# A change to a kernel

A Trainium2 kernel in Tile. Each change is traced through the code before it is run; then its result is given, and at the end why.

## The inputs

From the reference program:

~~~python
D_MODEL = 1024
BATCH = 1
SEQ = 256
DEPTH = 2
CHUNK = 64
N_A = DEPTH // 2
N_B = DEPTH - N_A
RET_HEADS = 4
RET_QK_DIM = D_MODEL // RET_HEADS
RET_V_DIM = 2 * D_MODEL // RET_HEADS
ROPE_BASE = 10000.0
FOX_HEADS = 16
FOX_HEAD_DIM = D_MODEL // FOX_HEADS
Q_BLOCK = 128
FORGET_BIAS = 3.0
D_FF = 2816
N_EXPERTS = 8
TOP_K = 2
D_FF_EXPERT = 3584
N_DENSE = (DEPTH + 1) // 2
N_MOE = DEPTH // 2
EPS = 1e-6
kernel_name = "yoco_retention_fox_moe_trunk"
_drawn_inputs = setup_inputs
def setup_inputs(seed: int = 0) -> dict:
    key = jax.random.key(seed)
    ks = jax.random.split(key, 32)
    D = D_MODEL
    f32 = jnp.float32
    def nrm(k, shape):
        return jax.random.normal(k, shape, f32)
    def w(k, shape, fan_in, scale=1.0):
        return nrm(k, shape) * (scale * fan_in ** -0.5)
    return {
        "x": nrm(ks[0], (BATCH, SEQ, D)),
        "c": nrm(ks[1], (BATCH, D)),
        "ada_w": w(ks[2], (DEPTH, D, 6 * D), D, 0.5),
        "ada_b": 0.02 * nrm(ks[3], (DEPTH, 6 * D)),
        "norm_g": 1.0 + 0.01 * nrm(ks[4], (DEPTH, 2, D)),
        "ret_w_in": w(ks[5], (N_A, D, 6 * D), D),
        "ret_w_o": w(ks[6], (N_A, 2 * D, D), 2 * D),
        "kv_ada_w": w(ks[7], (D, 2 * D), D, 0.5),
        "kv_ada_b": 0.02 * nrm(ks[8], (2 * D,)),
        "kv_norm_g": 1.0 + 0.01 * nrm(ks[9], (D,)),
        "fox_w_kv": w(ks[10], (D, 2 * D), D),
        "fox_w_f": w(ks[11], (D, FOX_HEADS), D),
        "fox_b_f": FORGET_BIAS + 0.1 * nrm(ks[12], (FOX_HEADS,)),
        "fox_w_qg": w(ks[13], (N_B, D, 2 * D), D),
        "fox_w_o": w(ks[14], (N_B, D, D), D),
        "ffn_w_gate": w(ks[15], (N_DENSE, D, D_FF), D),
        "ffn_w_up": w(ks[16], (N_DENSE, D, D_FF), D),
        "ffn_w_down": w(ks[17], (N_DENSE, D_FF, D), D_FF),
        "router_w": w(ks[18], (N_MOE, D, N_EXPERTS), D),
        "router_b": 0.01 * nrm(ks[19], (N_MOE, N_EXPERTS)),
        "moe_w_gate": w(ks[20], (N_MOE, N_EXPERTS, D, D_FF_EXPERT), D),
        "moe_w_up": w(ks[21], (N_MOE, N_EXPERTS, D, D_FF_EXPERT), D),
        "moe_w_down": w(ks[22], (N_MOE, N_EXPERTS, D_FF_EXPERT, D), D_FF_EXPERT),
        "final_ada_w": w(ks[23], (D, 2 * D), D, 0.5),
        "final_ada_b": 0.02 * nrm(ks[24], (2 * D,)),
        "final_norm_g": 1.0 + 0.01 * nrm(ks[25], (D,)),
    }
def setup_inputs(seed=0):
    import zlib
    import numpy as np
    out = dict(_drawn_inputs(seed))
    spreads = {}
    factors = {'norm_g': 4.051,
     'kv_ada_b': 7.619,
     'kv_norm_g': 8.0,
     'fox_w_f': 3.667,
     'fox_b_f': 8.0,
     'router_b': 4.41,
     'final_norm_g': 34.59,
     'final_ada_b': 2.995}
    for name, (base, spread) in spreads.items():
        noise = np.random.default_rng([zlib.crc32(name.encode()), seed]).standard_normal(out[name].shape)
        drawn = base * np.exp(spread * noise) if base else spread * noise
        out[name] = __import__('jax').numpy.asarray(drawn.astype(out[name].dtype))
    for name, factor in factors.items():
        out[name] = (out[name] * factor).astype(out[name].dtype)
    return out
~~~

## The kernel

This version passes the check below. Parts that the changes do not touch are left out, as marked.

~~~python
from contextlib import ExitStack
from functools import partial
import numpy as np
import concourse.bass as bass
import concourse.tile as tile
from concourse import mybir
from concourse._compat import with_exitstack
F32 = mybir.dt.float32
F32R = mybir.dt.float32r
I32 = mybir.dt.int32
AF = mybir.ActivationFunctionType
OP = mybir.AluOpType
AX = mybir.AxisListType
PSUM = bass.MemoryType.PSUM
D, S, KT, TT = 1024, 256, 8, 2
EPS = 1e-6
RH, CHUNK = 4, 64
FH = 16
DFF, NE, DFE = 2816, 8, 3584
NEG = -1e30
def constants():
    f = np.float32
    half = 128
# ... lines 24 to 41 left out
def trunk(ctx: ExitStack, tc: tile.TileContext, x, c, ada_w, ada_b, norm_g, ret_w_in, ret_w_o,
# ... lines 43 to 46 left out
    mm, vec, act = nc.tensor.matmul, nc.vector, nc.scalar
    def pool(name, bufs=1, **kw):
        return tc.tile_pool(name=name, bufs=bufs, reuse_waits="tile", **kw)
    keep = ctx.enter_context(pool("keep"))
    ps = ctx.enter_context(pool("ps", space=PSUM))
    wp = ctx.enter_context(pool("wp"))
    BANKS = {"mm": 4, "at": 4}
    def bank(shape, name="pm", tag="mm"):
        return ps.tile(shape, F32, tag=tag, bufs=BANKS[tag], name=name)
    def row_bcast(src, offset, n):
        return bass.AP(tensor=src.tensor, offset=src.offset + offset, ap=[[0, 128], [1, n]])
    def rearr(src, offset, pitch, kt, n):
        return bass.AP(tensor=src.tensor, offset=src.offset + offset,
                       ap=[[pitch, 128], [128 * pitch, kt], [1, n]])
    class Ring:
        def __init__(self, tag, dtype, n):
            self.tag, self.dtype, self.n = tag, dtype, 0
            self.base, self.more, self.phase = [(wp, n)], [], None
        def extend(self, p, n, phase):
            self.more, self.phase, self.n = [(p, n)], phase, 0
        def size(self, phase):
            return sum(k for _, k in self.slots(phase))
        def slots(self, phase):
            return (self.more if phase is not None and phase == self.phase else []) + self.base
        def tile(self, shape, phase=None):
            slots = self.slots(phase)
            i = self.n % sum(k for _, k in slots)
            self.n += 1
            for p, k in slots:
                if i < k:
                    return p.tile(shape, self.dtype, tag=self.tag, bufs=k, name=self.tag)
                i -= k
    NR, NW = 4, 6
    rawr, hir, lor = Ring("raw", F32, NR), Ring("whi", F32R, NW), Ring("wlo", F32R, NW)
    class Stream:
        def __init__(self):
            self.items, self.loaded, self.used, self.h = [], 0, 0, 0
            self.raws, self.made = {}, []
        def load(self, upto):
            while self.loaded < min(upto, len(self.items)):
                it = self.items[self.loaded]
                raw = rawr.tile(it["shape"], it.get("phase"))
                nc.sync.dma_start(raw, it["src"])
                self.raws[self.loaded] = raw
                self.loaded += 1
        def step(self, later):
# ... lines 93 to 109 left out
            else:
                hi = hir.tile(hs, it["phase"])
                act.copy(hi, part)
                lo = lor.tile(hs, it["phase"])
# ... lines 114 to 118 left out
        def done(self):
            del self.raws[self.used]
            self.used += 1
        def fill(self, spare=2, steps=3):
            later = []
            while self.used < len(self.items) and steps > 0:
                it = self.items[self.used]
                held = sum(lo is not None for _, lo in self.made)
                if "use" not in it and held >= hir.size(it["phase"]) - spare:
                    break
                self.step(later)
                steps -= 1
            return later
        def half(self, fill=True):
            while not self.made:
                self.start()
            w = self.made.pop(0)
            later = self.fill() if fill else []
            tick()
            for f in later:
                f()
            return w
        def start(self):
            later = []
            self.step(later)
            for f in later:
                f()
    stream = Stream()
    side, queue = [], []
    def tick():
        for g in side[::-1]:
            if next(g, "end") == "end":
                side.remove(g)
        if queue:
            g = queue.pop(0)
            if next(g, "end") != "end":
                side.append(g)
    def flush():
        while side or queue:
            tick()
    def split(hi, lo, src):
        act.copy(hi, src)
        vec.tensor_tensor(lo, src, hi.bitcast(F32), op=OP.subtract)
    p1 = ctx.enter_context(ExitStack())
    np1 = p1.enter_context(pool("np1"))
    rpool = lambda name, bufs=1: pool(name, bufs, side="right")
    order = ctx.enter_context(ExitStack())
    order.enter_context(tc.manual_schedule())
    xin_pool = ctx.enter_context(ExitStack())
    xp = xin_pool.enter_context(rpool("xp"))
    crow = xp.tile([8, 128], F32, name="crow")
    nc.sync.dma_start(crow, c.rearrange("b (k p) -> (b k) p", p=128))
    cm = keep.tile([128, 904], F32, name="cm")
    nc.sync.dma_start(cm[:, :256], misc[:, :256])
    ident, ones, tri, stri, iota = (cm[:, i * 128:(i + 1) * 128] for i in range(5))
    fmask, prio = cm[:, 640:896], cm[:, 896:904]
    xt = xp.tile([128, TT, D], F32, name="xt")
    nc.sync.dma_start(xt, x.rearrange("b (t p) d -> p (b t) d", p=128))
    invd = keep.tile([128, 1], F32, name="invd")
    vec.memset(invd, 1.0 / D)
    epsc = keep.tile([128, 1], F32, name="epsc")
    vec.memset(epsc, EPS)
    csil = keep.tile([128, KT], F32, name="csil")
    vcol = keep.tile([128, 152], F32, name="vcol")
    ng = lambda i: vcol[:, 112 + i * 8:120 + i * 8]
    kvg = vcol[:, 144:152]
    hT = np1.tile([128, KT, S], F32, name="hT")
    wf = keep.tile([128, KT, FH], F32, name="wf")
    bf = keep.tile([128, FH], F32, name="bf")
    rw = keep.tile([128, KT, NE], F32, name="rw")
    rb_ = keep.tile([NE, 1], F32, name="rb_")
    cols, rowp, early_rows = {}, [], []
    def ada_add(acc, raw, kt, kt0=0):
        if kt == kt0:
            vec.tensor_scalar(acc, raw[:, kt % 2, :], csil[:, kt:kt + 1], None, op0=OP.mult)
        else:
            vec.scalar_tensor_tensor(acc, raw[:, kt % 2, :], csil[:, kt:kt + 1], acc, op0=OP.mult, op1=OP.add)
    def ada_acc():
        return np1.tile([128, D], F32, tag="adaacc", bufs=4, name="adaacc")
    def ada_col(acc, key, bias):
        yield
        pc = bank([128, 8], name="pc", tag="at")
        for i in range(8):
            mm(pc[:, i:i + 1], acc[:, i * 128:(i + 1) * 128], ones[:, 0:1], start=True, stop=True)
        yield
        t = keep.tile([128, 8], F32, name=f"ada_{key}")
        vec.tensor_tensor(t, pc, bias, op=OP.add)
        cols[key] = t
    def ada_row(acc, key, off, plus, times):
        t = keep.tile([128, D], F32, name=key)
        off_t = rowp[0].tile([128, D], F32, tag="rowb", name="rowb")
# ... lines 210 to 212 left out
        for n in range(2):
            sl = slice(n * 512, (n + 1) * 512)
            pr = bank([128, 512], name="pr", tag="at")
            mm(pr, ones, acc[:, n * 512:(n + 1) * 512], start=True, stop=True)
            vec.scalar_tensor_tensor(t[:, sl], pr, plus, off_t[:, sl], op0=OP.add, op1=OP.add)
        if times is not None:
            g = rowp[0].tile([128, D], F32, tag="rowb", name="rowg")
# ... lines 220 to 225 left out
    ONPE, EARLY, MID = (0, 2), 5, 4
    def col_sum(m, block, v, start, stop):
        if start and m % 4 == 0:
            pcs.append(bank([128, 4], name="pc", tag="at"))
        mm(pcs[m // 4][:, m % 4:m % 4 + 1], block, v, start=start and m % 4 == 0, stop=stop, skip_group_check=True)
    def first_items(name):
        src, off, pitch, _ = ada_src(0, name)
        acc = first[name] = ada_acc()
        on_pe = ONPE if name == "sh1" else ()
        def use(raw, kt):
            if kt in on_pe:
                for m in range(8):
                    col_sum(m, raw[:, kt % 2, m * 128:(m + 1) * 128], csil[:, kt:kt + 1], kt == on_pe[0], False)
                return
            if name == "sc1" or kt < KT - 2:
                ada_add(acc, raw, kt, 1 if 0 in on_pe else 0)
                return
            sl = slice(kt % 2 * 512, kt % 2 * 512 + 512)
            for k in range(2):
                vec.scalar_tensor_tensor(acc[:, sl], raw[:, k, sl], csil[:, KT - 2 + k:KT - 1 + k], acc[:, sl],
                                         op0=OP.mult, op1=OP.add)
        return [dict(src=rearr(src, off + s * 256 * pitch, pitch, 2, D), shape=[128, 2, D],
                     use=lambda raw, k, s=s: use(raw, 2 * s + k)) for s in range(4)]
    ADA = ("sh1", "sc1", "g1", "sh2", "sc2", "g2")
    def ada_src(l, name):
        i = ADA.index(name)
        return ada_w, l * D * 6 * D + i * D, 6 * D, vcol[:, l * 48 + i * 8:l * 48 + i * 8 + 8]
    kept = []
    def gap():
        if kept:
            g = kept.pop(0)
            next(g)
            next(g)
            queue.insert(0, g)
    def ada_items(src, offset, pitch, finish, keep_back=False, rows=False):
        hold = {}
        def use(raw, kt):
# ... lines 263 to 265 left out
            if kt == KT - 1:
                def late():
                    yield
                    yield
                    yield from finish(hold["acc"])
                if rows and not rowp:
                    early_rows.append(finish(hold["acc"]))
                elif keep_back:
                    kept.append(finish(hold["acc"]))
                else:
                    side.append(late())
        return [dict(src=rearr(src, offset + s * 256 * pitch, pitch, 2, D), shape=[128, 2, D],
                     use=lambda raw, k, s=s: use(raw, 2 * s + k)) for s in range(4)]
    def ada_cols(l, name, keep_back=False):
        src, off, pitch, bias = ada_src(l, name)
        return ada_items(src, off, pitch, lambda acc: ada_col(acc, f"{name}_{l}", bias), keep_back)
    def kv_cols(i, key, keep_back=False):
        return ada_items(kv_ada_w, i * D, 2 * D,
                         lambda acc: ada_col(acc, key, vcol[:, 96 + i * 8:104 + i * 8]), keep_back)
    def rows(src, off, pitch, key, bias, plus, times):
        return ada_items(src, off, pitch, lambda acc: ada_row(acc, key, bias, plus, times), rows=True)
    def gain(key, g, name):
        t = keep.tile([128, KT], F32, name=name)
        vec.scalar_tensor_tensor(t, cols[key], 1.0, g, op0=OP.add, op1=OP.mult)
        return t
    K8, K4, K2 = ([128, KT, 256], "n"), ([128, 4, 512], "k"), ([128, 2, D], "n")
    def want(src, offset, pitch, kind, phase=None, native=False):
        shape, by = kind
        return [dict(src=rearr(src, offset, pitch, shape[1], shape[2]), shape=shape, by=by, phase=phase,
                     native=native)]
    def want4(src, offset, pitch, phase=None):
        return sum((want(src, offset + hf * 512 * pitch, pitch, K4, phase) for hf in range(2)), [])
    def mixed(weights, others, lo, hi):
        res, done = [], 0
        for i, w in enumerate(weights):
            res.append(w)
            upto = min(len(others), max(0, -(-len(others) * (i + 1 - lo) // max(1, hi - lo))))
            res += others[done:upto]
            done = max(done, upto)
        return res + others[done:]
    NJ, EJ = DFF // 256, DFE // 512
    PLAIN = ()
    MORE = (4, 1)
    SPREAD = (3, 74)
    KEEP = (False,)
# ... lines 311 to 329 left out
    for j in range(4):
        wx += want(fox_w_o, j * 256 * D, D, K2)
    stream.items += first_items("sc1") + first_items("sh1")
    stream.items.insert(7, wr.pop(0))
    stream.items += mixed(
        wr + wf_ + wx,
        ada_cols(0, "g1") + ada_cols(0, "sh2") + ada_cols(0, "sc2") + ada_cols(0, "g2", True)
# ... lines 337 to 342 left out
    for i in range(NE * EJ + 1):
        if i < NE * EJ:
            e, j = divmod(i, EJ)
            stream.items += want4(moe_w_gate, e * D * DFE + j * 512, DFE, "moe")
            stream.items += want4(moe_w_up, e * D * DFE + j * 512, DFE, "moe")
        if i:
            for hf in range(2):
                stream.items += want(moe_w_down, ((i - 1) * 512 + hf * 256) * D, D, K2, "moe",
                                     (i - 1) % EJ in PLAIN)
    def rsqrt(p, v, shape, name):
        iv = p.tile(shape, I32, name=name + "i", tag="rs_i", bufs=2)
        y = p.tile(shape, F32, name=name + "y", tag="rs_y", bufs=2)
        t = p.tile(shape, F32, name=name + "t", tag="rs_t", bufs=2)
        vec.tensor_scalar(iv, v.bitcast(I32), 1, None, op0=OP.logical_shift_right)
        vec.tensor_scalar(iv, iv, -1.0, 1597463007.0, op0=OP.mult, op1=OP.add)
        g = iv.bitcast(F32)
        for _ in range(3):
# ... lines 360 to 364 left out
    def newton(r, u, v):
        vec.reciprocal(r, v)
        vec.tensor_tensor(u, u, r, op=OP.mult)
        vec.tensor_tensor(u, u, r, op=OP.mult)
        vec.scalar_tensor_tensor(r, u, 1.5, r, op0=OP.add, op1=OP.mult)
    class Norm:
        def __init__(self, p):
            self.p, self.sq, self.n = p, [], 0
            self.st = bank([128, TT], name="st", tag="at")
            self.v = p.tile([128, TT], F32, name="nv")
            act.activation(self.v[:, 0:1], epsc, AF.Sqrt)
        def square(self, kt):
            sq = self.p.tile([128, S], F32, tag="mt", bufs=8, name="sq")
            act.activation(sq, hT[:, kt, :], AF.Square)
            self.sq.append(sq)
        def sum(self, upto=KT):
            while self.n < min(upto, len(self.sq)):
                for t in range(TT):
                    mm(self.st[:, t:t + 1], self.sq[self.n][:, t * 128:(t + 1) * 128], invd,
                       start=(self.n == 0 and t == 0), stop=(self.n == KT - 1), skip_group_check=True)
                self.n += 1
        def finish(self, fillers=(gap, gap)):
# ... lines 387 to 391 left out
            r = p.tile([128, TT], F32, name="nr")
            u = p.tile([128, TT], F32, name="nu")
            vec.tensor_scalar(u, self.st, EPS, -0.5, op0=OP.add, op1=OP.mult)
            newton(r, u, v)
            dg = p.tile([128, TT, 128], F32, name="dg")
            for t in range(TT):
                vec.tensor_scalar(dg[:, t, :], ident, r[:, t:t + 1], None, op0=OP.mult)
            self.rb = bank([128, S], name="rb", tag="at")
            mm(self.rb, ones, dg.rearrange("p t k -> p (t k)"), start=True, stop=True)
            fillers[1]()
        def modulate(self, g, sh, hi, lo=None):
            ts = []
            for kt in range(KT):
                t = self.p.tile([128, S], F32, tag="mt", bufs=8, name="mt")
                ts.append(t)
                vec.scalar_tensor_tensor(t, hT[:, kt, :], g[:, kt:kt + 1], self.rb, op0=OP.mult, op1=OP.mult)
            yield
            for kt, t in enumerate(ts):
                act.activation(hi[:, kt, :], t, AF.Identity, bias=sh[:, kt:kt + 1])
            if lo is not None:
                for kt, t in enumerate(ts):
                    vec.scalar_tensor_tensor(lo[:, kt, :], t, sh[:, kt:kt + 1], hi[:, kt, :].bitcast(F32),
                                             op0=OP.add, op1=OP.subtract)
                    yield
    def run(gen):
        for _ in gen:
            pass
    PASSES = ((0, 0), (1, 0), (0, 1))
    def proj_b(dst, xs, first=False):
        if first:
            w = [stream.half(), stream.half()]
            for i, (a, b) in enumerate(PASSES):
                for kt in range(KT):
                    for j in range(2):
                        mm(dst[:, j, :], w[j][a][:, kt, :], xs[b][:, kt, :], start=(kt + i + j == 0),
                           stop=(i == 2 and kt == KT - 1), skip_group_check=True)
            return
        for j in range(2):
            w = stream.half()
            for i, (a, b) in enumerate(PASSES):
                for kt in range(KT):
                    mm(dst[:, j, :], w[a][:, kt, :], xs[b][:, kt, :],
                       start=(kt == 0 and i == 0), stop=(kt == KT - 1 and i == 2))
    def proj_a(dsts, w, xs, kt0, nk, first, last):
        for t, dst in enumerate(dsts):
            for k in range(nk):
                for i, (a, b) in enumerate(PASSES):
                    mm(dst, xs[b][:, kt0 + k, t * 128:t * 128 + 128], w[a][:, k, :],
                       start=(first and k == 0 and i == 0), stop=(last and k == nk - 1 and i == 2))
    def proj_a4(dsts, xs):
        for i in range(4):
            proj_a(dsts, stream.half(), xs, i * 2, 2, i == 0, i == 3)
    def out_acc(acc, xs, nk, first, last, gcol=None, norm=None):
        for nt in range(KT):
            if nt % 4 == 0:
                w = stream.half(not last or nt == 0)
            for k in range(nk):
                for i, (a, b) in enumerate(PASSES):
                    mm(acc[nt // 2][:, nt % 2, :], w[a][:, k, nt % 4 * 128:nt % 4 * 128 + 128], xs[b][:, k, :],
                       start=(first and nt % 2 == 0 and k == 0 and i == 0),
                       stop=(last and k == nk - 1 and i == 2), skip_group_check=True)
            if last:
                if nt % 2:
                    for m in (nt - 1, nt):
                        vec.scalar_tensor_tensor(hT[:, m, :], acc[m // 2][:, m % 2, :], gcol[:, m:m + 1],
                                                 hT[:, m, :], op0=OP.mult, op1=OP.add)
                        norm.square(m)
                norm.sum(nt - 2)
    def accs():
        return [bank([128, 2, S], name=f"acc{i}") for i in range(4)]
    vrow = xp.tile([128, 2, 128], F32, name="vrow")
# ... lines 463 to 465 left out
    act.dma_start(vrow[96:112, 0, :], kv_ada_b.rearrange("(k p) -> k p", p=128))
    stream.load(NR)
    pv = bank([128, KT], tag="at")
    nc.tensor.transpose(pv, crow, ident[0:8, 0:8])
    act.activation(csil, pv, AF.Silu)
    norm = Norm(np1)
    for kt in range(0, KT, 2):
        px = bank([128, 2, S], name="px")
        for j in range(2):
            for t in range(TT):
                nc.tensor.transpose(px[:, j, t * 128:(t + 1) * 128],
                                    xt[:, t, (kt + j) * 128:(kt + j + 1) * 128], ident)
        act.copy(hT[:, kt:kt + 2, :], px)
        norm.square(kt)
        norm.square(kt + 1)
        norm.sum(kt)
    for _ in range(4):
        stream.start()
    norm.finish()
    pv = bank([128, 152], tag="at")
    nc.tensor.transpose(pv[:, 112:152], vrow[0:40, 1, :], ident[0:40, 0:40])
    nc.tensor.transpose(pv[:, 0:112], vrow[0:112, 0, :], ident[0:112, 0:112])
    act.copy(vcol, pv)
    for _ in range(EARLY):
        stream.start()
    g = ada_col(first["sc1"], "sc1_0", vcol[:, 8:16])
    next(g)
    next(g)
    for _ in range(MID):
        stream.start()
    run(g)
    xin_pool.close()
    with ExitStack() as st:
        rp = st.enter_context(rpool("rp"))
        ah = rp.tile([128, KT, S], F32R, name="ah")
        al = rp.tile([128, KT, S], F32R, name="al")
        sh = keep.tile([128, KT], F32, name="ada_sh1_0")
        shift = norm.modulate(gain("sc1_0", ng(0), "G00"), sh, ah, al)
        next(shift)
        for _ in range(10 - EARLY - MID):
            stream.start()
        los = []
        stream.step(los)
        stream.step(los)
        stream.start()
        stream.start()
        for m in range(8):
            col_sum(m, first["sh1"][:, m * 128:(m + 1) * 128], ones[:, 0:1], False, True)
        for n, pc in enumerate(pcs):
            vec.tensor_tensor(sh[:, n * 4:n * 4 + 4], pc, vcol[:, n * 4:n * 4 + 4], op=OP.add)
            los[n]()
        run(shift)
        rot = rp.tile([128, 2, S], F32, name="rot")
        act.dma_start(rot, rope)
        xs = (ah, al)
        zs = {}
        def rotary(name, first=False):
            pq = bank([128, 2, S], name="pq")
            proj_b(pq, xs, first)
            t1 = rp.tile([128, 2, S], F32, tag="rt1", name="rt1")
            t2 = rp.tile([128, 2, S], F32, tag="rt2", name="rt2")
            q = rp.tile([128, 2, S], F32, tag=name, bufs=2, name=name)
            vec.tensor_tensor(t1, pq, rot[:, None, 0, :].to_broadcast([128, 2, S]), op=OP.mult)
            vec.tensor_tensor(t2, pq, rot[:, None, 1, :].to_broadcast([128, 2, S]), op=OP.mult)
            vec.tensor_tensor(q[:, 0, :], t1[:, 0, :], t2[:, 1, :], op=OP.subtract)
            vec.tensor_tensor(q[:, 1, :], t1[:, 1, :], t2[:, 0, :], op=OP.add)
            return q
        def token_major(name, fn):
            dst = [bank([128, 512], name="pa") for _ in range(TT)]
            proj_a4(dst, xs)
            o = rp.tile([128, TT, 512], F32, tag=name, bufs=2, name=name)
            for t in range(TT):
                act.activation(o[:, t, :], dst[t], fn)
            return o
        def mix(h, q, k, v, sg, dec):
# ... lines 541 to 545 left out
            sd = rp.tile([128, 384], F32, tag="sd", bufs=1, name="sd")
# ... lines 547 to 550 left out
            mm(po[0], sd[:, 0:128], v[:, 0, :], start=True, stop=True)
            mm(po[1], sd[:, 128:256], v[:, 0, :], start=True, stop=False)
            mm(po[1], sd[:, 256:384], v[:, 1, :], start=False, stop=True)
            mv = rp.tile([128, TT, 2], F32, tag="mv", bufs=2, name="mv")
            for t in range(TT):
                bs = rp.tile([128, 6], F32, tag="bs", bufs=2, name="bs")
                vec.bn_stats(bs, po[t])
                vec.bn_aggr(mv[:, t, :], bs)
            var = rp.tile([128, TT], F32, tag="var", bufs=2, name="var")
# ... lines 560 to 568 left out
            zh = rp.tile([128, 4, S], F32R, tag="zh", bufs=3, name="zh")
            zl = rp.tile([128, 4, S], F32R, tag="zl", bufs=3, name="zl")
# ... lines 571 to 579 left out
        for h in range(RH):
# ... lines 581 to 586 left out
            dec = rp.tile([128, 384], F32, tag="dec", bufs=2, name="dec")
# ... lines 588 to 592 left out
        for h in range(RH):
            for kk in range(0, 4, 2):
                last = h == RH - 1 and kk == 2
                if last:
                    flush()
                    norm = Norm(np1)
                zh, zl = zs[h]
                out_acc(acc, (zh[:, kk:kk + 2, :], zl[:, kk:kk + 2, :]), 2, h == 0 and kk == 0, last,
                        cols.get("g1_0"), norm)
        norm.finish()
    with ExitStack() as st:
        fp = st.enter_context(rpool("fp"))
        mh = fp.tile([128, KT, S], F32R, name="mh")
        ml = fp.tile([128, KT, S], F32R, name="ml")
        run(norm.modulate(gain("sc2_0", ng(1), "G01"), cols["sh2_0"], mh, ml))
        xs = (mh, ml)
        acc = accs()
        hid = []
        for j in range(NJ + 1):
            if j < NJ:
                pg = bank([128, 2, S], name="pg", tag="at")
                proj_b(pg, xs, j == 0)
                hd = fp.tile([128, 2, S], F32, tag="hd", bufs=2, name="hd")
                act.activation(hd, pg, AF.Silu)
                pu = bank([128, 2, S], name="pu", tag="at")
                proj_b(pu, xs)
                vec.tensor_tensor(hd, pu, hd, op=OP.mult)
                hh = fp.tile([128, 2, S], F32R, tag="hh", bufs=2, name="hh")
                hl = fp.tile([128, 2, S], F32R, tag="hl", bufs=2, name="hl")
# ... lines 622 to 630 left out
    with ExitStack() as st:
        xp2 = st.enter_context(rpool("xp2"))
        kh = xp2.tile([128, KT, S], F32R, tag="kh", name="kh")
        kl = xp2.tile([128, KT, S], F32R, tag="kl", name="kl")
        qh = xp2.tile([128, KT, S], F32R, name="qh")
        ql = xp2.tile([128, KT, S], F32R, name="ql")
        rowp.append(xp2)
        side += early_rows
        Gk, Gq = gain("kvsc", kvg, "Gkv"), gain("sc1_1", ng(2), "G10")
        run(norm.modulate(Gk, cols["kvsh"], kh, kl))
        kv, xs = (kh, kl), (qh, ql)
        S3 = [128, TT, FH]
        Ft = xp2.tile(S3, F32, name="Ft")
        Fh = xp2.tile([FH, S], F32R, name="Fh")
        Fl = xp2.tile([FH, S], F32R, name="Fl")
        nsel = xp2.tile([FH, FH], F32R, name="nsel")
        wfh = xp2.tile([128, KT, FH], F32R, name="wfh")
        wfl = xp2.tile([128, KT, FH], F32R, name="wfl")
        def forget():
            pfT = bank([FH, S], name="pfT", tag="at")
            for i, (a, b) in enumerate(PASSES):
                for kt in range(KT):
                    mm(pfT, (wfh, wfl)[a][:, kt, :], kv[b][:, kt, :], start=(i == 0 and kt == 0),
                       stop=(i == 2 and kt == KT - 1))
            fT = xp2.tile([128, S], F32, tag="fz2", bufs=2, name="fT")[0:FH, :]
            act.copy(fT, pfT)
            yield
            yield
# ... lines 659 to 661 left out
            fz, fa, fe, fu, fl, fr = (xp2.tile(S3, F32, name=n) for n in ("fz", "fa", "fe", "fu", "fl", "fr"))
# ... lines 663 to 683 left out
            mm(pF[:, 0, :], tri, fz[:, 0, :], start=True, stop=True)
            mm(pF[:, 1, :], ones, fz[:, 0, :], start=True, stop=False)
            mm(pF[:, 1, :], tri, fz[:, 1, :], start=False, stop=True)
            vec.tensor_copy(Ft, pF)
            yield
# ... lines 689 to 694 left out
        def early():
            yield from norm.modulate(Gq, cols["sh1_1"], qh, ql)
        kT = xp2.tile([128, KT, S], F32, name="fkT")
        def keys(j):
            pk = bank([128, 2, S], name="pk")
            proj_b(pk, kv, j == 0)
            act.copy(kT[:, 2 * j:2 * j + 2, :], pk)
        def queries(j):
            pk = bank([128, 2, S], name="pk")
            proj_b(pk, xs)
            q = xp2.tile([128, 2, S], F32, tag="fqT", bufs=2, name="fqT")
            act.activation(q, pk, AF.Copy, scale=0.125)
            return q
        def inverse(sg):
            yield
            for n in range(4):
                part = sg[:, n * 128:(n + 1) * 128]
                vec.tensor_scalar(part, part, 1.0, None, op0=OP.add)
                vec.reciprocal(part, part)
                yield
        def out_gates(j):
            pk = bank([128, 2, S], name="pk")
            proj_b(pk, xs)
            sg = xp2.tile([128, 2, S], F32, tag="fsg", bufs=2, name="fsg")
            act.activation(sg, pk, AF.Exp, scale=-1.0)
            sgs[j] = sg
            side.append(inverse(sg.rearrange("p k n -> p (k n)")))
        def values(n):
            dst = [bank([128, 512], name="pv2") for _ in range(TT)]
            proj_a4(dst, kv)
            for t in range(TT):
                act.copy(vv[:, t, n * 512:(n + 1) * 512], dst[t])
        sgs, os_ = {}, {}
        def head(h, q):
            j, i, b0 = h // 4, h % 4 // 2, h % 2 * 64
            kt = h // 2
            yield
            sel = nsel[:, h:h + 1].to_broadcast([FH, 128])
            pS = bank([128, 384], name="pS", tag="at")
            for sl, nk in ((slice(0, 128), 128), (slice(128, 384), 256)):
                qs = q[b0:b0 + 64, i, 0:128] if nk == 128 else q[b0:b0 + 64, i, 128:256]
                mm(pS[:, sl], sel, Fh[:, 0:nk], start=True, stop=False)
                mm(pS[:, sl], sel, Fl[:, 0:nk], start=False, stop=False)
                mm(pS[:, sl], qs, kT[b0:b0 + 64, kt, 0:nk], start=False, stop=True)
            dm = xp2.tile([128, 384], F32, tag="dm", bufs=4, name="dm")
            vec.scalar_tensor_tensor(dm[:, 0:128], pS[:, 0:128], Ft[:, 0, h:h + 1], fmask[:, 128:256],
# ... lines 741 to 743 left out
            mx = xp2.tile([128, 2], F32, tag="mx", bufs=4, name="mx")
            vec.tensor_reduce(mx[:, 0:1], dm[:, 0:128], axis=AX.X, op=OP.max, negate=True)
            vec.tensor_reduce(mx[:, 1:2], dm[:, 128:384], axis=AX.X, op=OP.max, negate=True)
            sm = xp2.tile([128, 2], F32, tag="sm", bufs=4, name="sm")
# ... lines 748 to 757 left out
            pts = xp2.tile([128, 384], F32, tag="pts", bufs=2, name="pts")
            act.copy(pts, pT)
            yield
            if h % 2 == 0:
                os_[h // 2] = bank([128, S], name="oT", tag="at")
            oT = os_[h // 2]
            vs = slice(h * 64, h * 64 + 64)
            mm(oT[b0:b0 + 64, :], vv[:, 0, vs], pts[:, 0:256], start=True, stop=False, skip_group_check=True)
            mm(oT[b0:b0 + 64, 128:256], vv[:, 1, vs], pts[:, 256:384], start=False, stop=True,
               skip_group_check=True)
            if h % 2:
                z = xp2.tile([128, S], F32, tag="fz2", bufs=2, name="fz2")
                vec.tensor_tensor(z, oT, sgs[j][:, i, :], op=OP.mult)
                act.copy(fzh[:, h // 2, :], z)
                yield
                vec.tensor_tensor(fzl[:, h // 2, :], z, fzh[:, h // 2, :].bitcast(F32), op=OP.subtract)
            yield
        side.append(early())
        keys(0)
        split(wfh, wfl, wf)
        keys(1)
        keys(2)
        side.append(forget())
        keys(3)
        vv = xp2.tile([128, TT, D], F32, name="vv")
        values(0)
        values(1)
        fzh = xp2.tile([128, KT, S], F32R, tag="kh", name="fzh")
        fzl = xp2.tile([128, KT, S], F32R, tag="kl", name="fzl")
# ... lines 787 to 794 left out
                norm = Norm(np1)
            out_acc(acc, (fzh[:, 2 * j:2 * j + 2, :], fzl[:, 2 * j:2 * j + 2, :]), 2, j == 0, j == 3,
                    cols.get("g1_1"), norm)
    mo = ctx.enter_context(rpool("mo"))
    wp2 = ctx.enter_context(rpool("wp2"))
    rawr.extend(wp2, MORE[0], "moe")
    mth = mo.tile([128, TT, D], F32R, name="mth")
    mtl = mo.tile([128, TT, D], F32R, name="mtl")
    htok = mo.tile([128, TT, D], F32, name="htok")
    gates = mo.tile([128, TT, NE], F32, name="gates")
    posm = mo.tile([128, TT, NE], F32, name="posm")
    flag = mo.tile([128, 1], I32, name="flag")
    stream.load(stream.used + rawr.size("moe"))
    with ExitStack() as st:
        rt = st.enter_context(rpool("rt"))
        phts = []
        def turn_h(t):
            for n in range(2):
                pm = bank([128, 4, 128], name="pht")
                for k in range(4):
                    nc.tensor.transpose(pm[:, k, :], hT[:, n * 4 + k, t * 128:(t + 1) * 128], ident)
                phts.append((htok[:, t, n * 512:(n + 1) * 512], pm.rearrange("p k n -> p (k n)")))
        norm.finish([partial(turn_h, 0), partial(turn_h, 1)])
        for dst, src in phts[:2]:
            act.copy(dst, src)
        m32 = rt.tile([128, KT, S], F32, name="m32")
        run(norm.modulate(gain("sc2_1", ng(3), "G11"), cols["sh2_1"], m32))
        for dst, src in phts[2:]:
            act.copy(dst, src)
        pl = bank([NE, S], name="pl", tag="at")
        for kt in range(KT):
            mm(pl, rw[:, kt, :], m32[:, kt, :], start=(kt == 0), stop=(kt == KT - 1))
        lgT = rt.tile([NE, S], F32, name="lgT")
        act.activation(lgT, pl, AF.Identity, bias=rb_)
        for f in stream.fill(0, 1):
            f()
        pms = []
        for t in range(TT):
            for n in range(2):
                pm = bank([128, 4, 128], name="pmt")
                for k in range(4):
                    nc.tensor.transpose(pm[:, k, :], m32[:, n * 4 + k, t * 128:(t + 1) * 128], ident)
                pm = pm.rearrange("p k n -> p (k n)")
                sl = slice(n * 512, (n + 1) * 512)
                act.copy(mth[:, t, sl], pm)
                pms.append((mtl[:, t, sl], pm, mth[:, t, sl].bitcast(F32)))
        sh3 = [128, TT, NE]
        b8 = lambda a: a[:, :, None].to_broadcast(sh3)
        lg = bank(sh3, name="lg", tag="at")
        for t in range(TT):
            nc.tensor.transpose(lg[:, t, :], lgT[:, t * 128:(t + 1) * 128], ident[0:NE, 0:NE])
        prb = prio[:, None, :].to_broadcast(sh3)
        def top(src, name):
            m = mo.tile([128, TT], F32, name=name + "m")
            vec.tensor_reduce(m, src, axis=AX.X, op=OP.max)
            eq = rt.tile(sh3, F32, name=name + "e")
            vec.tensor_tensor(eq, src, b8(m), op=OP.is_equal)
            vec.tensor_tensor(eq, eq, prb, op=OP.mult)
            pm_ = rt.tile([128, TT], F32, name=name + "p")
            vec.tensor_reduce(pm_, eq, axis=AX.X, op=OP.max)
            oh = mo.tile(sh3, F32, name=name + "o")
            vec.tensor_tensor(oh, eq, b8(pm_), op=OP.is_equal)
            return m, oh
        m1, oh1 = top(lg, "t1")
        lg2 = rt.tile(sh3, F32, name="lg2")
        vec.scalar_tensor_tensor(lg2, oh1, -3e38, lg, op0=OP.mult, op1=OP.add)
        m2, oh2 = top(lg2, "t2")
        sel = rt.tile(sh3, F32, name="sel")
        vec.tensor_tensor(sel, oh1, oh2, op=OP.add)
        for o, pm, hi in pms:
            vec.tensor_tensor(o, pm, hi, op=OP.subtract)
        pc = bank([128, 3, NE], name="pcum", tag="at")
        mm(pc[:, 0, :], stri, sel[:, 0, :], start=True, stop=True)
        mm(pc[:, 1, :], ones, sel[:, 0, :], start=True, stop=False)
        mm(pc[:, 1, :], stri, sel[:, 1, :], start=False, stop=True)
        mm(pc[:, 2, :], ones, sel[:, 0, :], start=True, stop=False)
        mm(pc[:, 2, :], ones, sel[:, 1, :], start=False, stop=True)
        vec.scalar_tensor_tensor(posm, pc[:, 0:2, :], 1.0, sel, op0=OP.add, op1=OP.mult)
        vec.tensor_scalar(posm, posm, -1.0, None, op0=OP.add)
        P0 = mo.tile([128, TT, 128], F32R, name="P0")
        for t in range(TT):
            vec.tensor_scalar(P0[:, t, :], iota, posm[:, t, 0:1], None, op0=OP.is_equal)
        for f in stream.fill(0, 4):
            f()
        cmax = rt.tile([128, 1], F32, name="cmax")
        vec.tensor_reduce(cmax, pc[:, 2, :], axis=AX.X, op=OP.max)
        vec.tensor_scalar(cmax, cmax, 128.0, None, op0=OP.is_gt)
        vec.tensor_copy(flag, cmax)
    def weigh():
        e2, g1 = (mo.tile([128, TT], F32, name=n) for n in ("e2", "g1"))
        vec.tensor_tensor(e2, m2, m1, op=OP.subtract)
        yield
        act.activation(e2, e2, AF.Exp)
        yield
        vec.tensor_scalar(g1, e2, 1.0, None, op0=OP.add)
        vec.reciprocal(g1, g1)
        vec.tensor_tensor(e2, e2, g1, op=OP.mult)
        t8 = mo.tile(sh3, F32, name="t8")
        vec.tensor_tensor(t8, oh2, b8(e2), op=OP.mult)
        vec.tensor_tensor(gates, oh1, b8(g1), op=OP.mult)
        vec.tensor_tensor(gates, gates, t8, op=OP.add)
# ... lines 896 to 898 left out
    with ExitStack() as st:
# ... lines 900 to 904 left out
        gh = ep.tile([128, TT, NE], F32R, name="gh")
        gl = ep.tile([128, TT, NE], F32R, name="gl")
        idr = ep.tile([128, 128], F32R, name="idr")
        act.copy(idr, ident)
        ex = {}
        def gather(e, P=None):
            if P is None:
                P = ep.tile([128, TT, 128], F32R, tag="P", bufs=1, name="P")
                for t in range(TT):
                    vec.tensor_scalar(P[:, t, :], iota, posm[:, t, e:e + 1], None, op0=OP.is_equal)
                yield
            xe = [ep.tile([128, KT, 128], F32R, tag=nm, bufs=2, name=nm) for nm in ("xeh", "xel")]
            ex[e] = d = {"x": xe}
            for i, (src, dst) in enumerate(zip((mth, mtl), xe)):
                for n in range(2):
                    px = bank([128, 4, 128], name="pxe", tag="at")
                    for k in range(4):
                        kt = n * 4 + k
                        for t in range(TT):
                            mm(px[:, k, :], src[:, t, kt * 128:(kt + 1) * 128], P[:, t, :],
                               start=(t == 0), stop=(t == 1))
                    act.copy(dst[:, n * 4:n * 4 + 4, :], px)
                    yield
            if e == 0:
                yield from weigh()
                split(gh, gl, gates)
                yield
            pPT = bank([128, S], name="pPT", tag="at")
            for t in range(TT):
                mm(pPT[:, t * 128:(t + 1) * 128], P[:, t, :], idr, start=True, stop=True)
            d["PT"] = ep.tile([128, S], F32R, tag="PT", bufs=2, name="PT")
            act.copy(d["PT"], pPT)
            yield
            pg = bank([128, 2, NE], name="pgs", tag="at")
            i = 0
            for t in range(TT):
                for g in (gh, gl):
                    mm(pg[:, 0, :], P[:, t, :], g[:, t, :], start=(i == 0), stop=(i == 3))
                    i += 1
            d["gs"] = ep.tile([128, 1], F32, tag="gs", bufs=2, name="gs")
            vec.tensor_copy(d["gs"], pg[:, 0, e:e + 1])
            yield
        def turn(e, j, hd, res):
# ... lines 948 to 951 left out
            if j in PLAIN:
                h32 = ep.tile([128, 4, 128], F32, tag="eh32", bufs=1, name="eh32")
                act.copy(h32, pT)
                res.append(h32)
            else:
                hh = ep.tile([128, 4, 128], F32R, tag="ehh", bufs=2, name="ehh")
                hl = ep.tile([128, 4, 128], F32R, tag="ehl", bufs=2, name="ehl")
# ... lines 959 to 961 left out
        def down(e, j, res):
            if j == 0:
                yd[:] = [bank([128, 512], name="yd", tag="at") for _ in range(2)]
            for hf in range(2):
                for n in range(2):
                    w = stream.half()
                    first, last = j == 0 and hf == 0, j == EJ - 1 and hf == 1
                    if j in PLAIN:
                        for k in range(2):
                            mm(yd[n], res[0][:, hf * 2 + k, :], w[0][:, k, :], start=False, stop=last and k == 1)
                    else:
                        proj_a([yd[n]], w, res, hf * 2, 2, first, last)
            if j < EJ - 1:
                return
            yh = ep.tile([128, D], F32R, tag="yh", name="yh")
            yl = ep.tile([128, D], F32R, tag="yl", name="yl")
            ys = []
            for n in range(2):
                y = ep.tile([128, 512], F32, tag="y", bufs=2, name="y")
                vec.scalar_tensor_tensor(y, yd[n], ex[e]["gs"], g2row[:, n * 512:(n + 1) * 512],
                                         op0=OP.mult, op1=OP.mult)
                ys.append(y)
            for n, y in enumerate(ys):
                split(yh[:, n * 512:(n + 1) * 512], yl[:, n * 512:(n + 1) * 512], y)
            side.append(scatter(ex[e]["PT"], yh, yl))
        def scatter(PT, yh, yl):
            for n in range(2):
                sl = slice(n * 512, (n + 1) * 512)
                for t in range(TT):
                    yield
                    pz = bank([128, 512], name="psc", tag="at")
                    mm(pz, PT[:, t * 128:(t + 1) * 128], yh[:, sl], start=True, stop=False)
                    mm(pz, PT[:, t * 128:(t + 1) * 128], yl[:, sl], start=False, stop=True)
                    vec.tensor_tensor(htok[:, t, sl], htok[:, t, sl], pz, op=OP.add)
        g0 = gather(0, P0)
        for _ in range(4):
            next(g0)
        side.append(g0)
        todo = None
        for e in range(NE):
            for j in range(EJ):
                if j == EJ - 2 and e < NE - 1:
                    side.append(gather(e + 1))
                pgu = []
                for _ in range(2):
                    pd = bank([128, 512], name="pgu")
                    proj_a4([pd], ex[e]["x"])
                    pgu.append(pd)
                    if len(pgu) == 1:
                        hd = ep.tile([128, 512], F32, tag="ehd", bufs=2, name="ehd")
                        act.activation(hd, pd, AF.Silu)
                vec.tensor_tensor(hd, pgu[1], hd, op=OP.mult)
                if todo:
                    down(*todo)
                todo = (e, j, [])
                side.append(turn(e, j, hd, todo[2]))
        flush()
        down(*todo)
        flush()
    order.close()
    rv = nc.values_load(flag[0:1, 0:1], min_val=0, max_val=1)
    with tc.If(rv > 0):
        overflow(tc, pool, bank, rearr, ident, iota, posm, gates, mth, mtl, htok, g2row, pick,
                 moe_w_gate, moe_w_up, moe_w_down)
    with ExitStack() as st:
        fn = st.enter_context(pool("fn"))
        ss, v, r, u = (fn.tile([128, TT], F32, name=n) for n in ("fss", "fv", "fr", "fu"))
        act.activation(v[:, 0:1], epsc, AF.Sqrt)
        os = []
        for t in range(TT):
            sq = fn.tile([128, D], F32, tag="fsq", bufs=2, name="fsq")
            act.activation(sq, htok[:, t, :], AF.Square, accum_out=ss[:, t:t + 1])
            o = fn.tile([128, D], F32, tag="fo", bufs=2, name="fo")
# ... lines 1035 to 1038 left out
        newton(r, u, v)
        for t, o in enumerate(os):
            for n in range(2):
                sl = slice(n * 512, (n + 1) * 512)
# ... lines 1043 to 1045 left out
def overflow(tc, pool, bank, rearr, ident, iota, posm, gates, mth, mtl, htok, g2row, pick,
             moe_w_gate, moe_w_up, moe_w_down):
    nc = tc.nc
    mm, vec, act = nc.tensor.matmul, nc.vector, nc.scalar
    with ExitStack() as st:
        op = st.enter_context(pool("ov"))
        wv = st.enter_context(pool("ovw", bufs=2))
        with tc.For_i(0, NE, 1) as e:
            pk = op.tile([128, NE], F32, name="o_pk")
            nc.sync.dma_start(pk, pick[bass.ds(e, 1), :, :].rearrange("o p e -> p (o e)"))
            pe = op.tile([128, TT], F32, name="o_pe")
            ge = op.tile([128, TT], F32, name="o_ge")
            sc = op.tile([128, TT, NE], F32, name="o_sc")
            for src, dst in ((posm, pe), (gates, ge)):
                vec.tensor_tensor(sc, src, pk[:, None, :].to_broadcast([128, TT, NE]), op=OP.mult)
                vec.tensor_reduce(dst, sc, axis=AX.X, op=OP.add)
            vec.tensor_scalar(pe, pe, -128.0, None, op0=OP.add)
            P = op.tile([128, TT, 128], F32, name="o_P")
# ... lines 1064 to 1068 left out
            gs = op.tile([128, 1], F32, name="o_gs")
            vec.tensor_copy(gs, pg[:, 0:1])
            PT = op.tile([128, S], F32, name="o_PT")
# ... lines 1072 to 1075 left out
            xe = op.tile([128, KT, 128], F32, name="o_xe")
# ... lines 1077 to 1087 left out
            y = op.tile([128, D], F32, name="o_y")
            vec.memset(y, 0.0)
            for j in range(DFE // 512):
                pgu = []
                for w_ in (moe_w_gate, moe_w_up):
                    pd = bank([128, 512], name="o_pd")
                    for hf in range(2):
                        w = wv.tile([128, 4, 512], F32, tag="w", name="o_w")
# ... lines 1096 to 1098 left out
                        for k in range(4):
                            mm(pd, xe[:, hf * 4 + k, :], w[:, k, :], start=(hf == 0 and k == 0),
                               stop=(hf == 1 and k == 3))
                    pgu.append(pd)
                sg = op.tile([128, 512], F32, name="o_sg")
                act.activation(sg, pgu[0], AF.Silu)
# ... lines 1105 to 1108 left out
                hT = op.tile([128, 4, 128], F32, name="o_hT")
                vec.tensor_copy(hT, pT)
                w = wv.tile([128, 4, D], F32, tag="wd", bufs=1, name="o_wd")
                nc.sync.dma_start(w, moe_w_down[0, bass.ds(e, 1), j * 512:(j + 1) * 512, :]
                                  .rearrange("o (k p) n -> p (o k) n", p=128))
                for n in range(2):
                    sl = slice(n * 512, (n + 1) * 512)
                    pd = bank([128, 512], name="o_py")
                    for k in range(4):
                        mm(pd, hT[:, k, :], w[:, k, sl], start=(k == 0), stop=(k == 3))
                    vec.tensor_tensor(y[:, sl], y[:, sl], pd, op=OP.add)
            vec.scalar_tensor_tensor(y, y, gs, g2row, op0=OP.mult, op1=OP.mult)
            for n in range(2):
# ... lines 1122 to 1126 left out
_INS = ["x", "c", "ada_w", "ada_b", "norm_g", "ret_w_in", "ret_w_o", "kv_ada_w", "kv_ada_b",
# ... lines 1128 to 1130 left out
def kernel(**inputs):
    import concourse.bacc as _bacc
    import concourse.tile as _tile
    from concourse.bass_utils import run_bass_kernel_spmd as _run
    nc = _bacc.Bacc("TRN2", target_bir_lowering=False, num_devices=1)
    data = {n: inputs[n] for n in _INS}
    data.update(constants())
    arrays, args = {}, []
    for name, a in data.items():
        a = np.ascontiguousarray(a)
        arrays[f"in_{name}_dram"] = a
        args.append(nc.dram_tensor(f"in_{name}_dram", a.shape, mybir.dt.from_np(a.dtype),
                                   kind="ExternalInput").ap())
    args.append(nc.dram_tensor("out_0_dram", (1, S, D), F32, kind="ExternalOutput").ap())
# ... lines 1145 to 1149 left out
~~~

## The check

Each version is built for the chip and then run in the instruction-level simulator with its race detector on. The run must end, and the outputs must be finite and agree with the reference within bounds. A version can fail by a data race, a semaphore race, a deadlock, NaN or inf, wrong values, a read of memory that it has not written, or a refusal by the build. The simulator fills memory that was never written with NaN and refuses most reads of bytes that still belong to an earlier tile. Tile gives a tile its slot at its first write; tiles of one tag take their slots in the order in which the code first writes them, while other ready work may be reordered; a deadlock over slots is found when the kernel is built.

## Change 1, to the kernel above

~~~diff
--- before.py
+++ after.py
@@ -438,7 +438,18 @@
                 for i, (a, b) in enumerate(PASSES):
                     mm(dst, xs[b][:, kt0 + k, t * 128:t * 128 + 128], w[a][:, k, :],
                        start=(first and k == 0 and i == 0), stop=(last and k == nk - 1 and i == 2))
-    def proj_a4(dsts, xs):
+    def proj_a4(dsts, xs, between=None):
+        if between:
+            ws = [stream.half() for _ in range(4)]
+            for b, passes in enumerate(((0, 1), (0,))):
+                for i, w in enumerate(ws):
+                    for k in range(2):
+                        for a in passes:
+                            mm(dsts[0], xs[b][:, i * 2 + k, :], w[a][:, k, :], start=(i + k + a + b == 0),
+                               stop=(b == 1 and i == 3 and k == 1))
+                if b == 0:
+                    between()
+            return
         for i in range(4):
             proj_a(dsts, stream.half(), xs, i * 2, 2, i == 0, i == 3)
     def out_acc(acc, xs, nk, first, last, gcol=None, norm=None):
@@ -807,6 +818,9 @@
     stream.load(stream.used + rawr.size("moe"))
     with ExitStack() as st:
         rt = st.enter_context(rpool("rt"))
+        strir, onesr = (rt.tile([128, 128], F32R, name=n) for n in ("strir", "onesr"))
+        act.copy(strir, stri)
+        act.copy(onesr, ones)
         phts = []
         def turn_h(t):
             for n in range(2):
@@ -826,8 +840,6 @@
             mm(pl, rw[:, kt, :], m32[:, kt, :], start=(kt == 0), stop=(kt == KT - 1))
         lgT = rt.tile([NE, S], F32, name="lgT")
         act.activation(lgT, pl, AF.Identity, bias=rb_)
-        for f in stream.fill(0, 1):
-            f()
         pms = []
         for t in range(TT):
             for n in range(2):
@@ -859,17 +871,17 @@
         lg2 = rt.tile(sh3, F32, name="lg2")
         vec.scalar_tensor_tensor(lg2, oh1, -3e38, lg, op0=OP.mult, op1=OP.add)
         m2, oh2 = top(lg2, "t2")
-        sel = rt.tile(sh3, F32, name="sel")
+        sel = rt.tile(sh3, F32R, name="sel")
         vec.tensor_tensor(sel, oh1, oh2, op=OP.add)
         for o, pm, hi in pms:
             vec.tensor_tensor(o, pm, hi, op=OP.subtract)
         pc = bank([128, 3, NE], name="pcum", tag="at")
-        mm(pc[:, 0, :], stri, sel[:, 0, :], start=True, stop=True)
-        mm(pc[:, 1, :], ones, sel[:, 0, :], start=True, stop=False)
-        mm(pc[:, 1, :], stri, sel[:, 1, :], start=False, stop=True)
-        mm(pc[:, 2, :], ones, sel[:, 0, :], start=True, stop=False)
-        mm(pc[:, 2, :], ones, sel[:, 1, :], start=False, stop=True)
-        vec.scalar_tensor_tensor(posm, pc[:, 0:2, :], 1.0, sel, op0=OP.add, op1=OP.mult)
+        mm(pc[:, 0, :], strir, sel[:, 0, :], start=True, stop=True)
+        mm(pc[:, 1, :], onesr, sel[:, 0, :], start=True, stop=False)
+        mm(pc[:, 1, :], strir, sel[:, 1, :], start=False, stop=True)
+        mm(pc[:, 2, :], onesr, sel[:, 0, :], start=True, stop=False)
+        mm(pc[:, 2, :], onesr, sel[:, 1, :], start=False, stop=True)
+        vec.scalar_tensor_tensor(posm, pc[:, 0:2, :], 1.0, sel.bitcast(F32), op0=OP.add, op1=OP.mult)
         vec.tensor_scalar(posm, posm, -1.0, None, op0=OP.add)
         P0 = mo.tile([128, TT, 128], F32R, name="P0")
         for t in range(TT):
@@ -994,9 +1006,12 @@
                     mm(pz, PT[:, t * 128:(t + 1) * 128], yl[:, sl], start=False, stop=True)
                     vec.tensor_tensor(htok[:, t, sl], htok[:, t, sl], pz, op=OP.add)
         g0 = gather(0, P0)
-        for _ in range(4):
+        next(g0)
+        next(g0)
+        def between():
             next(g0)
-        side.append(g0)
+            next(g0)
+            side.append(g0)
         todo = None
         for e in range(NE):
             for j in range(EJ):
@@ -1005,7 +1020,8 @@
                 pgu = []
                 for _ in range(2):
                     pd = bank([128, 512], name="pgu")
-                    proj_a4([pd], ex[e]["x"])
+                    proj_a4([pd], ex[e]["x"], between)
+                    between = None
                     pgu.append(pd)
                     if len(pgu) == 1:
                         hd = ep.tile([128, 512], F32, tag="ehd", bufs=2, name="ehd")
~~~

### Trace

1. Hunks in order.
   - `proj_a4` gains `between`: four `stream.half()` results are kept in `ws`, then a b=0 sweep, `between()`, and a b=1 sweep. It touches tags `whi`/`wlo` and one `pgu` bank.
   - `strir` and `onesr` are new F32R tiles in `rt`, [128,128] each.
   - `stream.fill(0, 1)` is removed.
   - `sel` becomes F32R, the five `pc` matmuls take F32R operands, and `posm` reads `sel.bitcast(F32)`.
   - Only two `next(g0)` run before the loop. The other two and `side.append(g0)` move into `between`.
   - The first `proj_a4` call passes `between`, which is then set to None.

2. F32R count matmuls. `act.copy(strir, stri)` and `act.copy(onesr, ones)` precede the matmuls in code, and `sel` is written by `vec.tensor_tensor(sel, oh1, oh2, op=OP.add)`. Does rounding harm values? `sel` holds 0 or 1, because the second pick is taken after `-3e38` masks the first. `ones` and `stri` are presumably 0/1 masks, but `constants` is partly left out. PSUM sums in fp32 and counts reach 256, so they stay exact. Both operands of each matmul are now F32R, as in `mm(pg[:, 0, :], P[:, t, :], g[:, t, :], ...)`, which is also 8 columns wide. The bitcast keeps 4-byte elements. The growth in `rt` is 1 KiB per partition, and `rt` closes before `ep` opens. This closes.

3. Start and stop flags. `start=(i + k + a + b == 0)` holds only at i=k=a=b=0, the first matmul of the group. At b=1 the sum is at least 1. `stop` is true once, at b=1, i=3, k=1. The products are hi·hi and lo·hi at b=0, then hi·lo at b=1: the same three as `PASSES = ((0, 0), (1, 0), (0, 1))`. The intervening gather matmuls go to tag "at", a different bank from `pgu` in tag "mm". Values would be right.

4. Who writes `xs` before it is read? `gather(0, P0)` skips the `P is None` block. Its first yield comes after i=0, n=0 and its second after i=0, n=1, so two calls fill `xeh` completely. The b=0 sweep reads only `xs[0]` = `xeh`. `between()` performs i=1, n=0 and n=1, each a set of `mm(px...)` followed by `act.copy(dst[:, n * 4:n * 4 + 4, :], px)`, which fills `xel`. The b=1 sweep reads `xs[1]` = `xel`. The data order is right, and it makes every b=1 matmul depend on two ScalarE copies traced in `between()`.

5. How many weight slots do the four `half()` calls need? `NR, NW = 4, 6` gives six slots for `whi` and six for `wlo`. A possible "moe" extension of these rings (`MORE = (4, 1)`) is not printed, so call the size S: 6, or perhaps 7. `half` does `w = self.made.pop(0)` and then `self.fill()`, which steps up to three times while `held` < S − 2. `held` counts only `self.made`, so the popped halves in `ws` are not counted.

6. State on entry. The last `out_acc` calls `half(True)` at nt=0, filling `made` to 4 when S=6, and `half(False)` at nt=4, leaving 3. Then `stream.fill(0, 4)` breaks at held 6, so it takes three steps. Does removing `fill(0, 1)` change this? Before, 3+1+2 = 6; now 3+3 = 6. The removed fill changes only when the copies are issued. Call the halves m0..m5; they fill the six base slots.

7. The four calls with S=6 (limit 4).
   - half 1: pop m0, held 5, no step.
   - half 2: pop m1, held 4, no step.
   - half 3: pop m2, held 3, one step makes m6.
   - half 4: pop m3, held 3, one step makes m7.

   At half 3 the seven halves m0..m6 are live: three popped with no matmul yet traced, three waiting, and the new one. There are six slots.

8. The same with S=7 (limit 5).
   - half 1: held 5, no step.
   - half 2: held 4, m6 is made and takes the extra slot.
   - half 3: held 4, m7 is made; `slots` sends it to the base ring, whose six slots hold m0..m5.

   Eight live halves meet seven slots. In general, three popped plus S − 2 made is S + 1, so enlarging the ring does not help once `fill` reaches its limit. A smaller starting `made` does not help either: from 4 with S=7, the first call steps to 5 and the third call again reaches 8. The older two-at-once user, `proj_b(..., first=True)`, holds two, and 2 + (S − 2) = S fits exactly. That fixes what `spare=2` covers.

9. Is the overflowing write merely late, or stuck? The write is `act.copy(hi, part)`, traced inside `fill` in half 3, on ScalarE. Its slot is free only when every reader of m0 is done. The last readers of m0 are the matmuls at b=1, i=0, which read `xel`. `xel` comes from `act.copy(dst..., px)` in `between()`, traced after half 3 on the same ScalarE queue. The Trainium skill states that ScalarE's queue is strict FIFO.

   So ScalarE waits at the m6/m7 copy for TensorE's b=1 matmuls on m0, and those wait for a ScalarE copy behind the blocked one. That is a cycle.

10. Could the order be broken by rescheduling? `order.enter_context(tc.manual_schedule())` is open here and `order.close()` comes after the expert loop, so code order is taken per engine. Could an earlier release help? The b=0 matmuls are not the last accessors, because b=1 uses `w[0]` of every half, that is, the `whi` tile itself. The `wlo` tiles are released after b=0, but `whi` is the blocked ring. `step` is partly left out, yet its printed branch writes `hi` on ScalarE. The items at this point are the plain "moe" gate and up items, with `PLAIN = ()`, so `native` halves do not enter.

11. Remaining places. `tick()` inside the four halves cannot advance `g0`, since `side.append(g0)` runs in `between()`; no generator is re-entered. `between = None` after the first call keeps later calls on the old path. Later `proj_a4` calls use each half at once and raise no slot question.

12. Weighing. Values, flags and operand types hold. The certain fault is the four held halves against a ring whose refill leaves room for two. At the third `half()`, a ScalarE copy needs m0's slot, which only the b=1 sweep frees, and that sweep needs later ScalarE copies. The forecast is a deadlock over slots, most likely found during the build. The residual doubt is the left-out part of `step` and the exact meaning of the manual schedule.

Verdict before the run: it deadlocks (chance of passing: 9 in 100).

### Result

The version deadlocked.

~~~text
DeadlockException: Deadlock detected!
Tile whi_6711 (needed by I-6712, InstTensorCopy from kernel.py::112) is waiting for a slot of tag 'whi' (without tag= or offset=, a tile's tag is its name) of pool 'wp' (bufs=6); all of that tag's slots are held by whi_6314, whi_6354, whi_6393, whi_6652, whi_6657, whi_6660.
Tile raw_6715 (needed by I-6716, InstDMACopy from kernel.py::89) is waiting for a slot of tag 'raw' (without tag= or offset=, a tile's tag is its name) of pool 'wp' (bufs=4); all of that tag's slots are held by raw_6312, raw_6391, raw_6655, raw_6705.
If the tiles on a line above must be live at the same time, raise bufs= for their tag or give some of them another tag.
  line 1161, in kernel: with _tile.TileContext(nc) as tc:
~~~

## Trying a fix

Steps 7 to 9 found this: `whi_6711` (I-6712, `kernel.py::112`) is the refill's write, and the tag's six listed holders leave no slot; `raw_6715` is stuck behind it. The four halves kept in `ws` must be taken without a refill, so `half(False)` suits that list.

~~~diff
--- before.py
+++ after.py
@@ -441,5 +441,5 @@
     def proj_a4(dsts, xs, between=None):
         if between:
-            ws = [stream.half() for _ in range(4)]
+            ws = [stream.half(False) for _ in range(4)]
             for b, passes in enumerate(((0, 1), (0,))):
                 for i, w in enumerate(ws):
~~~

By step 6, six halves wait on entry; four pops leave two and trace no new copy before `between()`. Even an empty `made` would need only four slots. Refills resume in the next `proj_a4`, after the b=1 matmuls that release the held halves: one popped, one waiting and three new make five. The remaining risk is the left-out part of `step`, the F32R counts and the 1 KiB growth in `rt`, whose checks the deadlock may have hidden. Chance of passing: 86 in 100.

The patched version passed the check.

The pass confirms that four pops without a refill remove the cycle, and that the rest of the change passes the check, though nothing ran on a chip. That `raw_6715` is "stuck behind it" was a guess: the message lists that wait separately. The patch cures the fault. It gives up the refills during the four calls. `proj_b` with `first` also holds halves, but its two fit the spare.

## Why change 1 failed

The rule comes from the code: where `manual_schedule` keeps code order per engine, a refill traced before the last use of a held half needs a slot beyond those held if that last use waits for work behind the refill on its engine, and `held` counts only `self.made`. The four halves in `ws` exceed the two that `spare=2` leaves room for, and the b=1 matmuls, their last use, read `xel`, which ScalarE writes only after the blocked refill copy. Before the change `proj_a` used each half before the next `half()`, so the slot that a refill took over never waited for a later copy on ScalarE.

On a chip. The build stops while the instructions are being ordered, so no program exists and nothing reaches a chip.

The trace in hindsight. The forecast was right, by the right cause; steps 7 to 9 decided it.

Step 4 is false in "every b=1 matmul depend on two ScalarE copies". By the bytes, each reads one slice `i * 2 + k`, written by one of the two copies in `between()`; the cycle needs only one.

The recounts in steps 6 to 8 hold: 3+3 = 6 on entry, seven live halves for six slots, eight for seven. The message confirms six full slots in `wp`. It leaves open whether an extra "moe" slot exists and which `half()` call made the blocked tile. Step 10 took `manual_schedule` to keep code order without a printed line that shows it; the branch of `step` that it relied on matches the instruction blamed. The patched version passed, so its doubt about the left-out part of `step` hid no further fault that the check finds.

To carry over. When a change holds several ring tiles across a later phase, count the popped tiles together with those the prefetcher adds during the pops, and check whether the refill's engine must also produce what that later phase reads.
